# A change to a kernel

A Trainium2 kernel in raw Bass. Each change is traced through the code before it is run; then its result is given, and at the end why.

## The inputs

From the reference program:

~~~python
D_MODEL = 2048
BATCH = 1
SEQ = 256
DEPTH = 1
CTX_LEN = 256
GRID_W = 64
GLA_HEADS = 4
GLA_V_WIDTH = D_MODEL // 2
GLA_K_WIDTH = GLA_V_WIDTH // 2
GLA_HEAD_K = GLA_K_WIDTH // GLA_HEADS
GLA_HEAD_V = GLA_V_WIDTH // GLA_HEADS
GLA_GATE_RANK = 16
GLA_GATE_TEMP = 16.0
GLA_CHUNK = 64
HY_WIDTH = D_MODEL // 2
HY_EMB_DIM = 33
HY_FILTER_HIDDEN = 64
HY_N_INNER = 2
HY_FAST_DECAY = 0.3
HY_SLOW_DECAY = 1.5
HY_DECAY_TARGET = 1e-2
FFN_HIDDEN = ((8 * D_MODEL // 3 + 255) // 256) * 256
NORM_EPS = 1e-6
IN_SIZES = (GLA_K_WIDTH, GLA_K_WIDTH, GLA_V_WIDTH, GLA_GATE_RANK, GLA_GATE_RANK,
            GLA_V_WIDTH, 3 * HY_WIDTH, 2 * D_MODEL)
IN_WIDTH = sum(IN_SIZES)
IN_OFFSETS = tuple(sum(IN_SIZES[:i + 1]) for i in range(len(IN_SIZES) - 1))
CTX_COL_START = IN_SIZES[0]
CTX_COL_END = sum(IN_SIZES[:5])
kernel_name = "hybrid_gla_hyena_dit_layer"
~~~

The reference program's inputs, by name, type and shape:

~~~text
x: float32 [1, 256, 2048]
c: float32 [1, 2048]
ctx: float32 [1, 256, 2048]
c_ctx: float32 [2048]
w_ada: float32 [1, 2048, 12288]
b_ada: float32 [1, 12288]
norm_pre_mix: float32 [1, 2048]
norm_post_mix: float32 [1, 2048]
norm_pre_ffn: float32 [1, 2048]
norm_post_ffn: float32 [1, 2048]
w_in: float32 [1, 2048, 10272]
gla_wg_f: float32 [1, 16, 512]
gla_bg_f: float32 [1, 512]
gla_wg_b: float32 [1, 16, 512]
gla_bg_b: float32 [1, 512]
gla_norm: float32 [1, 256]
hy_short_w: float32 [1, 3, 3072]
hy_short_b: float32 [1, 3072]
hy_emb_w: float32 [1, 33, 64]
hy_emb_b: float32 [1, 64]
hy_mlp_w: float32 [1, 2, 64, 64]
hy_mlp_b: float32 [1, 2, 64]
hy_freq: float32 [1, 3, 64]
hy_out_w: float32 [1, 64, 2048]
hy_skip: float32 [1, 1024]
p_gla: float32 [1, 1024, 2048]
p_hy: float32 [1, 1024, 2048]
w_out: float32 [1, 2048, 2048]
ffn_gate: float32 [1, 2048, 5632]
ffn_up: float32 [1, 2048, 5632]
ffn_down: float32 [1, 5632, 2048]
~~~

## The kernel

This version passes the check below. Parts that the changes do not touch are left out, as marked.

~~~python
import math
from contextlib import ExitStack
import numpy as np
import concourse.bass as bass
from concourse import mybir
D, SEQ, CTX = 2048, 256, 256
HEADS, DK, DV, RANK = 4, 128, 256, 16
KW_, VW_ = HEADS * DK, HEADS * DV
CHUNK, TEMP = 64, 16.0
HY, EMB, HID = 1024, 33, 64
FFN = 5632
EPS = 1e-6
P = 128
KD = D // P
C_Q, C_K, C_V, C_LR = 0, KW_, 2 * KW_, 2 * KW_ + VW_
C_G = C_LR + 2 * RANK
C_ZH = C_G + VW_
C_MG = C_ZH + 3 * HY
K_ID, K_ONE, K_TRI, K_TRC, K_REL, K_FWD = 0, 128, 256, 640, 896, 1408
K_SEL = K_FWD + 1024
K_END = K_SEL + 32
def layer(nc, x, c, ctxt, c_ctx, w_ada, b_ada, n_pre_mix, n_post_mix, n_pre_ffn, n_post_ffn, w_in,
# ... lines 23 to 27 left out
    MUL, ADD, SUB = ALU.mult, ALU.add, ALU.subtract
    es = ExitStack()
    with es:
        def sem(name):
            return es.enter_context(nc.semaphore(name))
        KB = 1024
        O_RAW, O_HI, O_A2, O_ACC, O_GB = 0, 32 * KB, 48 * KB, 56 * KB, 64 * KB
        O_HX, O_RC, O_M, O_C = 72 * KB, 104 * KB, 136 * KB, 192 * KB
        O_COL = O_C + K_END * 4
# ... lines 37 to 40 left out
        es.enter_context(nc.sbuf_tensor("arena", [P, ARENA], u8))
        BASE = nc.sbuf_base - ARENA
        def at(name, off, shape, dt=f32):
            return nc.alloc_sbuf_tensor_at(name, shape, dt, offset=BASE + off)
# ... lines 45 to 51 left out
        hxc = at("hxc", O_HX, [P, 2, KD, 512], f32r)
        hx, hc = hxc[:, 0], hxc[:, 1]
        ada_raw = [at(f"ada_raw{i}", O_M + o * KB, [P, 4, 512]) for i, o in enumerate((0, 8, 48))]
        kvp = at("kvp", O_A2, [P, 12, 512])
        win = at("win", O_HX + 8 * KB, [P, 2, HY])
# ... lines 57 to 60 left out
        kk = at("kk", O_RC + 16 * KB, [P, 2, 2, HY])
        toks = at("toks", O_M + 16 * KB, [P, 4, D])
        outw = at("outw", O_RC + 24 * KB, [HID, D])
        modrow = at("modrow", O_EVC, [P, 512])
        lrq = at("lrq", O_EVC, [P, 512])
        lrw = at("lrw", O_C + K_TRI * 4, [P, KD, 32])
        hdn = at("hdn", O_C + K_TRI * 4 + 2048, [HID, 2, 256])
# ... lines 68 to 73 stand in the diff
        mlpw = at("mlpw", O_RAW + 5 * KB + 256, [HID, 2, HID])
        vrow1 = at("vrow1", O_RAW + 8 * KB, [P, P])
# ... lines 76 to 91 left out
        ssq = at("ssq", O_RC + 28 * KB, [P, HEADS, SEQ])
# ... lines 93 to 113 left out
        pa = at("pa", O_M + 38 * KB, [P, 2, SEQ])
# ... lines 115 to 126 left out
        cp = at("cp", O_C, [P, K_END])
        col1 = at("col1", O_COL, [P, P])
        col2 = at("col2", O_COL + 512, [P, 112])
        modc = at("modc", O_COL + 960, [P, 6, KD])
# ... lines 131 to 133 left out
        st = at("st", O_COL + 1472, [P, 40])
        eps = at("eps", O_COL + 1632, [P, 1])
# ... lines 136 to 145 left out
        ps = es.enter_context(nc.psum_tensor("ps", [P, 4096], f32))
        def bank(b, n=1):
            return ps[:, 512 * b:512 * (b + n)]
        def halves(b, part):
            return bank(b, 2).rearrange("p (t h n) -> p t h n", t=2, h=2)[:, :, part, :]
        kk_dram = nc.dram_tensor("kk_dram", [P, 4 * HY], f32, kind="Internal").ap()
# ... lines 152 to 158 stand in the diff
        ada_in = [sem(f"ada_in{i}") for i in range(3)]
        ada_mm, ada_rows = sem("ada_mm"), sem("ada_rows")
        ada_cols, ada_mod = sem("ada_cols"), sem("ada_mod")
# ... lines 162 to 169 stand in the diff
        hi_done, lo_done, mm_done = sem("hi_done"), sem("lo_done"), sem("mm_done")
        ev_act, ev_dve, gate_done = sem("ev_act"), sem("ev_dve"), sem("gate_done")
        x_sem = {e: sem(f"step_{e}") for e in "pda"}
        a2_in = [sem(f"a2_in{i}") for i in range(2)]
        a2_done = sem("a2_done")
        s_wgz, s_kks, s_kkl, s_inv = sem("s_wgz"), sem("s_kks"), sem("s_kkl"), sem("s_inv")
        s_row = [sem(f"s_row{i}") for i in range(4)]
        s_x1 = sem("s_x1")
        j_act, j_dve, j_pe = sem("j_act"), sem("j_dve"), sem("j_pe")
        j_cols, j_mod, j_x, w_half = sem("j_cols"), sem("j_mod"), sem("j_x"), sem("w_half")
        j_sum, j_xn, w_sq = sem("j_sum"), sem("j_xn"), sem("w_sq")
# ... lines 181 to 190 left out
        GROUPS = ([("q", i, 4) for i in range(2)] + [("g", i, 4) for i in range(4)]
# ... lines 192 to 194 left out
        UNITS = [(None, "kv", u % 3, u // 3, False) for u in range(NKV)]
# ... lines 196 to 201 left out
        N_GRP = {kind: [n for n, gr in enumerate(GROUPS) if gr[0] == kind] for kind, _, _ in GROUPS}
        def last_unit(n):
# ... lines 204 to 210 stand in the diff
            return 3 + u % 5 if u < NKV else u % RING
        def arrival(u):
# ... lines 213 to 215 left out
        def banks_of(n):
            kind, i, _ = GROUPS[n]
# ... lines 218 to 234 stand in the diff
        def steps_at(u):
            return [n for n, s in enumerate(STEPS) if s[2] == u]
        def upto(table, engine, n):
            return sum(engine in s[-1] for s in table[:n + 1])
        def enter_step(eng, me, table, sems, n):
            order = table[n][-1]
            k = order.index(me)
            for e in (order[:k] if k else "pda"):
                v = upto(table, e, n if k else n - 1)
# ... lines 244 to 254 stand in the diff
        START += [("sine", i, "pda") for i in range(3)]
# ... lines 256 to 269 stand in the diff
            w3 = w_in.rearrange("(k p) n -> p k n", p=P)
            if kind == "kv":
                return w3[:, 2 * q:2 * q + 2, C_K + 512 * i:C_K + 512 * (i + 1)], 2
            if kind in ("q", "g", "zh", "mg"):
                c0 = {"q": C_Q, "g": C_G, "zh": C_ZH, "mg": C_MG}[kind] + 256 * i
# ... lines 275 to 280 left out
        def _(sp):
            for v, r0, nr in ((c, 0, 16), (c_ctx, 16, 16)):
                sp.dma_start(vrow1[r0:r0 + nr, :], v.rearrange("a (r n) -> (a r) n", n=P)
# ... lines 284 to 296 stand in the diff
                    sp.wait_ge(ada_mm, n - 2)
                for c_ in range(2):
                    sp.dma_start(ada_raw[n % 3][:, :, 256 * c_:256 * (c_ + 1)],
                                 ada[:, 4 * (n % 4):4 * (n % 4) + 4, c_,
                                     256 * (n // 4):256 * (n // 4 + 1)]).then_inc(ada_in[n % 3], 16)
            def weight_load(uu):
                if NKV <= uu < NKV + 3:
                    sp.wait_ge(a2_done, 32)
                    sp.wait_ge(ada_cols, NB)
                elif NKV + 3 <= uu < NKV + RING:
                    unit_done(sp, max(u for u in range(NKV) if slot_of(u) == uu - NKV))
                elif uu >= NKV + RING:
                    unit_done(sp, uu - RING)
                elif uu >= 5:
                    unit_done(sp, uu - 5)
                srcw, kt_n = unit_source(uu)
                dst = raw[:, slot_of(uu), :].rearrange("p (k n) -> p k n", k=kt_n)
                sp.dma_start(dst, srcw).then_inc(arrival(uu)[0], 16)
            for n in range(3):
                ada_load(n)
# ... lines 317 to 331 stand in the diff
                weight_load(uu)
            gate3 = w_gate.rearrange("(k p) n -> p k n", p=P)
            up3 = w_up.rearrange("(k p) n -> p k n", p=P)
            with sp.Fori(0, NG // 2) as it:
                for j in range(16):
                    w3 = (gate3, up3)[j // 4 % 2]
                    sp.wait_ge(mm_done, it * 16 + (NM + j - RING + 1))
# ... lines 339 to 342 left out
            with sp.Fori(0, FFN // P // 4) as it:
                for j in range(8):
                    sp.wait_ge(mm_done, it * 8 + (NM + NF + j - RING + 1))
# ... lines 346 to 349 left out
            for t in range(2):
                for hh in range(2):
                    sp.wait_ge(e_dve, 1 + 2 * t + hh)
                    sp.dma_start(out[P * t:P * (t + 1), 1024 * hh:1024 * (hh + 1)],
                                 yo[:, t, 1024 * hh:1024 * (hh + 1)]).then_inc(s_out, 16)
# ... lines 355 to 363 stand in the diff
                    pool.wait_ge(a2_done, a - 1)
                r = a % 32
                if a < 32:
                    c0, k, dst = 3 * D + 1024 * (a // 16), a % 16, a2k[:, a % 2, :]
                else:
# ... lines 369 to 379 stand in the diff
            pool.wait_ge(s_zero, 4)
# ... lines 381 to 398 stand in the diff
                a2_load(a)
            pool.wait_ge(ev_dve, N_GRP["w"][0])
# ... lines 401 to 404 left out
            pool.dma_start(grow[:], b_ada[:, 5 * D:6 * D].broadcast_to([P, D])).then_inc(s_row[2], 16)
# ... lines 406 to 408 left out
            pool.dma_start(acc[:], n_post_ffn.broadcast_to([P, D])).then_inc(s_row[3], 16)
        @block.scalar
        def _(act):
            mine = [0]
            def link(ins):
                mine[0] += 1
                ins.then_inc(c_act, 1)
                act.wait_ge(c_act, mine[0])
# ... lines 417 to 426 left out
            def start_step(name, i=0):
                enter_step(act, "a", START, t_sem, startno(name, i))
                done = t_sem["a"]
                if name == "turn":
                    act.wait_ge(s_zero, 3)
                    nc.scalar.activation(cs, col1[:, 0:2 * KD].rearrange("p (a k) -> p a k", a=2),
                                         ACT.Silu).then_inc(done, 1)
# ... lines 434 to 442 stand in the diff
                    unit_done(act, uu - 4)
                nc.scalar.activation(hi[:, uu % 4, :], raw[:, slot_of(uu), :], ACT.Copy
                                     ).then_inc(hi_done, 1)
            def rows(b):
                act.wait_ge(ada_mm, 4 * b + 4)
# ... lines 448 to 490 stand in the diff
                    spectrum(4)
                if b < NB - 1:
                    rows(b + 1)
                    if b == 2:
# ... lines 495 to 501 stand in the diff
                    spectrum(7)
            def evac(n):
# ... lines 504 to 525 left out
            def step(n):
# ... lines 527 to 545 left out
                elif name == "cum":
# ... lines 547 to 549 left out
                    nc.scalar.activation(em[:].rearrange("p a b n -> p (a b) n"), r, ACT.Exp,
                                         scale=-1.0).then_inc(done, 1)
                elif name == "mix":
                    nc.scalar.activation(ot[:, 2 * i:2 * i + 2, :],
                                         bank(0).rearrange("p (e n) -> p e n", e=2), ACT.Copy)
                    nc.scalar.activation(o2[:], bank(0).rearrange("p (e n) -> p e n", e=2),
# ... lines 556 to 563 stand in the diff
            for uu in range(NKV + 3, NM):
                cut_high(uu)
# ... lines 566 to 580 left out
            def root(dst, src, part):
                return nc.scalar.activation(st[:, dst:dst + 1], st[:, src:src + 1], ACT.Sqrt,
                                            bias=part, scale=1.0 / D)
# ... lines 584 to 675 left out
        def _(dve):
            mine = [0]
            V = nc.vector
            def link(ins):
                mine[0] += 1
                ins.then_inc(c_dve, 1)
                dve.wait_ge(c_dve, mine[0])
# ... lines 683 to 685 left out
            def start_step(name, i=0):
                enter_step(dve, "d", START, t_sem, startno(name, i))
                done = t_sem["d"]
                if name == "turn":
                    if i == 0:
# ... lines 691 to 697 left out
                        link(ins)
                    else:
# ... lines 700 to 706 stand in the diff
                                         MUL, ADD))
                    link(V.tensor_scalar(hdt[:, 1, :], hdt[:, 1, :], -big, None, ADD))
# ... lines 709 to 716 left out
            def filter_part(m):
                i, cols = m // 4, slice(512 * (m // 2 % 2), 512 * (m // 2 % 2 + 1))
                if m == 0:
                    dve.wait_ge(s_win, 32)
                dve.wait_ge(flt_pe, m + 1)
                ins = V.tensor_tensor((filt_f, filt_b)[m % 2][:, cols], bank(7), win[:, i, cols], MUL)
                if m % 2 == 0:
                    ins.then_inc(flt_dve, 1)
                    return
                link(ins)
                if m == 1 or m == 3:
                    link(V.memset(filt_b[0:1, cols], 0.0))
                V.tensor_tensor(filt_e[:, i, cols], filt_f[:, cols], filt_b[:, cols], ADD)
                V.tensor_tensor(filt_o[:, i, cols], filt_f[:, cols], filt_b[:, cols], SUB
                                ).then_inc(flt_dve, 1)
            def a2(a):
                r = a % 32
                dve.wait_ge(a2_in[a % 2], 16 * (a // 2 + 1))
                if a < 32:
                    k, src, dst = a % 16, a2k[:, a % 2, :], acck[:]
                    if a == 16:
                        dve.wait_ge(ada_cols, 5)
                else:
# ... lines 740 to 746 stand in the diff
                        dve.wait_ge(j_cols, 1)
                if k == 0:
                    V.tensor_scalar(dst, src, cs[:, 0, 0:1], None, MUL).then_inc(a2_done, 1)
                else:
# ... lines 751 to 761 stand in the diff
                kt_ = slice(2 * b, 2 * b + 2)
                if b in (4, 7):
                    k0 = 8 * (b // 7)
                    V.tensor_tensor(modc[:, 5, k0:k0 + 8], bank(6)[:, 16:24],
                                    col1[:, B_SH2 + k0:B_SH2 + k0 + 8], ADD)
                V.tensor_tensor(modc[:, 2:4, kt_], m[:, 0], modb[:, 0, :, kt_], ADD)
# ... lines 768 to 793 stand in the diff
                        (vl, vc)[s_][:, t, 512 * (g_ - 1):512 * g_]
                V.tensor_tensor(dst, bank(idx % 4), part, ADD).then_inc(kv_ev, 1)
            def cut_low(uu):
                V.tensor_tensor(lo[:, slot_of(uu), :], raw[:, slot_of(uu), :],
                                hi[:, uu % 4, :].bitcast(f32), SUB).then_inc(lo_done, 1)
            def unit_low(uu):
                dve.wait_ge(hi_done, uu + 1)
# ... lines 801 to 836 stand in the diff
                dve.wait_ge(ev_act, n + 1)
# ... lines 838 to 841 left out
                elif kind in ("g", "mg"):
                    if kind == "g":
                        dve.wait_ge(x_sem["p"], upto(STEPS, "p", stepno("ctxs")))
                    dst = (g if kind == "g" else mg)[:, 2 * i:2 * i + 2]
                    V.tensor_tensor(dst, halves(b, 0), evc[:], ADD).then_inc(ev_dve, 1)
                elif kind == "zh":
                    link(V.tensor_tensor(evc[:], halves(b, 0), evc[:], ADD))
                    part, tile0 = i // 4, 2 * (i % 4)
                    dst = (x0[:, tile0:tile0 + 2], u_[:, tile0:tile0 + 2], zc[:])[part]
# ... lines 851 to 1107 left out
            def finish_tile(t):
# ... lines 1109 to 1116 left out
                for half in range(2):
                    cols = slice(1024 * half, 1024 * (half + 1))
# ... lines 1119 to 1132 left out
        def _(pe):
            mm, turn = nc.tensor.matmul, nc.tensor.transpose
            def start_step(name, i=0):
# ... lines 1136 to 1142 stand in the diff
                    pe.wait_ge(s_vec, 16 * 7)
                    turn(bank(5)[:, 0:112], vrow2[:], ident[0:112, 0:112]).then_inc(done, 1)
# ... lines 1145 to 1151 stand in the diff
                    pe.wait_ge(t_sem["a"], upto(START, "a", startno("sine", 2)))
                else:
                    pe.wait_ge(flt_dve, m)
                i, c0 = m // 4, HY * (m % 2) + 512 * (m // 2 % 2)
                mm(bank(7), hdn[:, 0, P * i:P * (i + 1)], outw[:, c0:c0 + 512], start=True, stop=True
                   ).then_inc(flt_pe, 1)
            def spectrum(m):
                if m == 0:
                    pe.wait_ge(s_fwd, 16)
                    pe.wait_ge(flt_dve, 8)
# ... lines 1162 to 1164 left out
                src = (filt_e, filt_o)[k]
# ... lines 1166 to 1169 left out
            def ada_unit(n):
                pe.wait_ge(ada_in[n % 3], 32 * (n // 3 + 1))
                if n >= 4 and n % 4 == 0:
                    pe.wait_ge(ada_mod, n // 4)
                for q in range(4):
                    ins = mm(bank(6)[32 * q:32 * q + 32, :], csp[:, 4 * (n % 4) + q, :],
                             ada_raw[n % 3][:, q, :], start=(n % 4 == 0), stop=(n % 4 == 3),
                             tile_position=(0, 32 * q))
                ins.then_inc(ada_mm, 1)
            def columns(b):
                pe.wait_ge(ada_rows, b + 1)
                for r in range(4):
                    ins = mm(bank(6)[:, 2 * r:2 * r + 2], modrow[:, P * r:P * (r + 1)], sel[:, 0:2],
                             start=True, stop=True)
                if b in (4, 7):
                    pe.wait_ge(a2_done, 16 * (1 + b // 7))
                    for j in range(8):
# ... lines 1187 to 1197 stand in the diff
            def rank_products(m):
# ... lines 1199 to 1205 stand in the diff
                             lrw[:, k, :], toks[:, :, P * k:P * (k + 1)], start=(m == 0),
                             stop=(m == 3), tile_position=(0, 32 * q))
# ... lines 1208 to 1212 left out
            def token_products(b, feat, t, k, uu, c0, first, last):
                h_, l_ = feat[:, k, P * t:P * (t + 1)], feat[:, k, 256 + P * t:256 + P * (t + 1)]
                w_h, w_l = hi[:, uu % 4, c0:c0 + 512], lo[:, slot_of(uu), c0:c0 + 512]
                mm(bank(b), h_, w_h, start=first, stop=False)
# ... lines 1217 to 1233 stand in the diff
                n, kind, i, q, _ = UNITS[uu]
                b = banks_of(n)
                if q == 0:
# ... lines 1237 to 1239 left out
                    if kind == "p" and i == 0:
                        for e in "pda":
                            if e != "p":
                                pe.wait_ge(x_sem[e], upto(STEPS, e, stepno("red")))
# ... lines 1244 to 1250 left out
                elif kind == "p":
                    feat, bb = (ohl, b) if q < 2 else (yhl, b + 2)
# ... lines 1253 to 1265 left out
            def step(n):
                name, i, _, order = STEPS[n]
# ... lines 1268 to 1274 stand in the diff
                    for q in range(4):
                        ins = mm(bank(q), ones, acc[:, 512 * q:512 * (q + 1)], start=True, stop=True)
# ... lines 1277 to 1283 left out
                elif name == "ctxw":
                    pe.wait_ge(s_tri, 16)
                    for d in range(2):
                        for t in range(2):
                            far = 1 - t if (t == 0) == (d == 0) else None
                            cols = slice(512 * d, 512 * (d + 1))
# ... lines 1290 to 1385 left out
            def head_squares():
                for e in range(2):
                    ins = mm(bank(3)[:, 0:SEQ], ones, o2[:, e, :], start=(e == 0), stop=(e == 1))
                return ins
# ... lines 1390 to 1405 stand in the diff
                    if b == NB - 1:
                        ins.then_inc(mm_done, NKV)
                for idx in range(12):
                    kv_piece(b, idx)
# ... lines 1410 to 1415 stand in the diff
                        else:
                            columns(b + 1)
# ... lines 1418 to 1559 left out
    win = np.exp(-tt * deltas[None, :]).astype(f)
# ... lines 1561 to 1592 left out
~~~

## The check

Each version is built for the chip and then run in the instruction-level simulator with its race detector on. The run must end, and the outputs must be finite and agree with the reference within bounds. A version can fail by a data race, a semaphore race, a deadlock, NaN or inf, wrong values, a read of memory that it has not written, or a refusal by the build. The simulator fills memory that was never written with NaN and refuses most reads of bytes that still belong to an earlier tile.

## Change 1, to the kernel above

~~~diff
--- before.py
+++ after.py
@@ -68,6 +68,7 @@
         a2k = at("a2k", O_RAW, [P, 2, 1024])
         acck = at("acck", O_RAW + 8 * KB, [P, 1024])
         junk = at("junk", O_GB, [P, D])
+        junkc = at("junkc", O_HX + 16 * KB, [P, D])
         hdt = at("hdt", O_RAW, [HID, 4, 256])
         ztile = at("ztile", O_RAW + 4 * KB, [EMB, 256])
         embw = at("embw", O_RAW + 5 * KB, [EMB, HID])
@@ -152,7 +153,7 @@
         s_emb, s_fwd = sem("s_emb"), sem("s_fwd")
         s_vec = sem("s_vec")
         s_zero = sem("s_zero")
-        s_x, s_ctx = sem("s_x"), sem("s_ctx")
+        s_x, s_ctx = sem("s_x"), [sem(f"s_ctx{i}") for i in range(2)]
         s_rms, s_norm = sem("s_rms"), sem("s_norm")
         s_lrw, s_tri = sem("s_lrw"), sem("s_tri")
         s_win = sem("s_win")
@@ -162,8 +163,8 @@
         turned, evt_done, hx_done = sem("turned"), sem("evt_done"), sem("hx_done")
         flt_pe, flt_dve = sem("flt_pe"), sem("flt_dve")
         spec_pe, spec_act = sem("spec_pe"), sem("spec_act")
-        kv_pe, kv_ev = sem("kv_pe"), sem("kv_ev")
-        s_id, s_vec1 = sem("s_id"), sem("s_vec1")
+        kv_pe, kv_ev, kv_ev0 = sem("kv_pe"), sem("kv_ev"), sem("kv_ev0")
+        s_id, s_vec0, s_vec1 = sem("s_id"), sem("s_vec0"), sem("s_vec1")
         t_sem = {e: sem(f"start_{e}") for e in "pda"}
         kvw_in = [sem(f"kvw_in{i}") for i in range(5)]
         w_in_s = [sem(f"w_in{i}") for i in range(RING)]
@@ -204,7 +205,7 @@
             return NKV + sum(cnt for _, _, cnt in GROUPS[:n + 1]) - 1
         def unit_done(eng, u):
             if u < NKV:
-                eng.wait_ge(kv_pe, 4 * (u + 1))
+                eng.wait_ge(kv_pe, 4 * (u + 1) if u >= 3 else 8 + 2 * u)
             else:
                 eng.wait_ge(mm_done, u + 1)
         def slot_of(u):
@@ -218,17 +219,18 @@
             if kind in ("p", "w"):
                 return 4 * (i % 2)
             return 4 + 2 * (n % 2)
-        STEPS = [("lrsum", 0, 25, "apd"), ("decay", 1, 30, "pad"), ("ctxw", 0, 32, "pad"),
-                 ("ctxs", 0, 34, "pa"), ("decay", 0, 37, "pad"), ("kstate", 0, 39, "pad"),
-                 ("kturn", 0, 41, "pad")]
+        STEPS = [("lrsum", 0, 25, "apd"), ("decay", 1, 27, "pad"), ("ctxw", 0, 32, "pad"),
+                 ("ctxs", 0, 35, "pa"), ("decay", 0, 37, "pad"), ("kstate", 0, 42, "pad"),
+                 ("kturn", 0, 44, "pad")]
         for h in range(HEADS):
-            STEPS += [("cum", h, 43 + 8 * h, "pad"), ("score", h, 46 + 8 * h, "pd"),
-                      ("mix", h, 49 + 8 * h, "pa")]
-        STEPS += [("sumsq", 0, 76, "pda"), ("onorm", 0, 78, "d"), ("onorm", 1, 80, "d"),
-                  ("onorm", 2, 82, "d"), ("onorm", 3, 84, "d"), ("uturn", 0, 87, "pa")]
-        STEPS += [("dft", i, 93 + 5 * i, "pd") for i in range(4)]
-        STEPS += [("idft", 0, 114, "pd"), ("idft", 1, 118, "pd"), ("red", 0, 121, "pd"),
-                  ("cut", 0, 124, "d"), ("row", 0, 127, "d"), ("cut", 1, 133, "d")]
+            STEPS += [("cum", h, 46 + 8 * h, "pad"), ("score", h, 49 + 8 * h, "pd"),
+                      ("mix", h, 52 + 8 * h, "pa")]
+        STEPS += [("sumsq", 0, 79, "pda"), ("onorm", 0, 81, "d"), ("gsilu", 0, 82, "a"),
+                  ("onorm", 1, 83, "d"), ("gsilu", 1, 84, "a"), ("onorm", 2, 85, "d"),
+                  ("onorm", 3, 87, "d"), ("uturn", 0, 90, "pa")]
+        STEPS += [("dft", i, 96 + 5 * i, "pd") for i in range(4)]
+        STEPS += [("idft", 0, 117, "pd"), ("idft", 1, 121, "pd"), ("red", 0, 124, "pd"),
+                  ("cut", 0, 127, "d"), ("row", 0, 130, "d"), ("cut", 1, 136, "d")]
         PLACE = {(0, 0): 0, (0, 2): 1, (1, 1): 2, (1, 2): 3, (0, 1): 4, (1, 0): 5}
         def stepno(name, i=0):
             return next(n for n, s in enumerate(STEPS) if s[:2] == (name, i))
@@ -244,11 +246,11 @@
                 if v and (k or e != me):
                     eng.wait_ge(sems[e], v)
         A2_CHUNK = [3, 2, 4, 5]
-        A2_KV = [(5, 7), (3, 7, 11), (0, 2, 4, 6, 9, 11), (0, 2, 3, 4, 6, 11), (0, 2, 3, 4, 6, 11),
-                 (0, 2, 3, 4, 6, 11), (0, 2, 3), ()]
-        A2_AT = ([28 + int(2.4 * a) for a in range(24)] + [96 + 2 * a for a in range(8)]
-                 + [131 + 2 * a for a in range(14)] + [160 + 6 * a for a in range(5)]
-                 + [193 + 2 * a for a in range(13)])
+        A2_KV = [(), (3, 7, 9), (0, 2, 4, 6, 10), (0, 2, 3, 4, 5, 6, 10, 11), (0, 2, 3, 4, 6, 11),
+                 (0, 2, 3, 4, 6, 11), (0, 2, 3, 6), ()]
+        A2_AT = ([28 + int(2.4 * a) for a in range(19)] + [99 + 2 * a for a in range(13)]
+                 + [134 + 2 * a for a in range(13)] + [160 + 6 * a for a in range(5)]
+                 + [198 + int(1.6 * a) for a in range(14)])
         def a2_at(u):
             return [32 + a for a, v in enumerate(A2_AT) if v == u]
         START = [("turn", 0, "pda"), ("turn", 1, "pd")]
@@ -256,14 +258,25 @@
         def startno(name, i=0):
             return next(n for n, s in enumerate(START) if s[:2] == (name, i))
         NB = 8
-        AFTER = [{1: "a", 3: "at", 5: "a", 8: "a", 9: "c"}, {0: "a", 1: "at", 3: "a", 6: "a", 8: "c"}]
-        AFTER += [{0: "a", 1: "at", 2: "a", 5: "a", 7: "c"} for _ in range(NB - 3)] + [{}]
-        MOD_AT = [9, 8] + [7] * (NB - 3)
-        FILT_AFTER = [{1: 0, 4: 1, 7: 2, 10: 3}, {0: 4, 2: 5, 4: 6, 6: 7}] + [{}] * (NB - 2)
-        SPEC_AFTER = {0: 0, 1: 1, 2: 2, 3: 3, 4: 4, 6: 5, 8: 6, 10: 7}
+        AFTER = [{1: "a", 4: "x", 5: "a", 7: "at", 8: "a", 9: "c"},
+                 {0: "a", 1: "at", 3: "a", 5: "a", 7: "c", 10: "a"}]
+        AFTER += [{0: "a", 1: "t", 3: "a", 5: "a", 7: "c", 10: "a"} for _ in range(NB - 4)]
+        AFTER += [{0: "a", 1: "t", 3: "a", 5: "a", 7: "c"}, {}]
+        MOD_AT = 7
+        FILT_AFTER = [{6: 0, 8: 1, 10: 2, 11: 3}, {0: 4, 2: 5, 4: 6, 6: 7}] + [{}] * (NB - 2)
+        SPEC_AFTER = {0: 0, 1: 1, 2: 2, 3: 3, 4: 4, 6: 5, 8: 6, 9: 7}
         LR_BEFORE = {3: 0, 4: 1, 5: 2, 7: 3}
         def nth_unit(b, idx):
-            return 4 * (b + 1) + sum(AFTER[b].get(i, "").count("a") for i in range(idx))
+            return 4 * (b + 1) + (b > 1) + sum(AFTER[b].get(i, "").count("a") for i in range(idx))
+        def piece(b, idx):
+            if b:
+                return idx // 4, idx // 2 % 2, idx % 2
+            return idx // 2 % 3, idx // 6, idx % 2
+        def parts_out(eng, n):
+            if n <= 12:
+                eng.wait_ge(kv_ev0, n)
+            else:
+                eng.wait_ge(kv_ev, n - 12)
         block = es.enter_context(nc.Block())
         def unit_source(u):
             n, kind, i, q, last = UNITS[u]
@@ -284,13 +297,7 @@
                              ).then_inc(s_vec1, 16)
             for c0, c1 in ((K_ID, K_ONE + P), (K_SEL, K_END)):
                 sp.dma_start(cp[:, c0:c1], k_pack[:, c0:c1]).then_inc(s_id, 16)
-            for v, r0, nr in ((b_ada[:, 0:2 * D], 32, 32), (b_ada[:, 3 * D:5 * D], 64, 32),
-                              (n_pre_mix, 96, 16), (n_pre_ffn, 112, 16)):
-                sp.dma_start(vrow1[r0:r0 + nr, :], v.rearrange("a (r n) -> (a r) n", n=P)
-                             ).then_inc(s_vec1, 16)
-            for t0, t, landed in ((0, x, s_x), (2, ctxt, s_ctx)):
-                sp.dma_start(toks[:, t0:t0 + 2, :], t.rearrange("(t p) n -> p t n", p=P)
-                             ).then_inc(landed, 16)
+            sp.dma_start(toks[:, 0:2, :], x.rearrange("(t p) n -> p t n", p=P)).then_inc(s_x, 16)
             ada = w_ada[:, 0:2 * D].rearrange("(k p) (c n) -> p k c n", p=P, c=2)
             def ada_load(n):
                 if n >= 3:
@@ -317,15 +324,22 @@
             weight_load(0)
             ada_load(3)
             weight_load(1)
+            for t in range(2):
+                sp.dma_start(toks[:, 2 + t, :], ctxt[P * t:P * (t + 1), :]).then_inc(s_ctx[t], 16)
             weight_load(2)
             for b in range(NB - 1):
                 for n in range(3):
                     ada_load(4 * b + 4 + n)
-                for g_ in range(2):
-                    weight_load(3 * b + 3 + g_)
+                    if b == 0 and n == 1:
+                        sp.dma_start(outw[:], out_w).then_inc(s_win, 16)
+                weight_load(3 * b + 3)
+                if b == 0:
+                    sp.dma_start(win[:], k_win.rearrange("(t p) n -> p t n", p=P)
+                                 ).then_inc(s_win, 16)
                 ada_load(4 * b + 7)
+                weight_load(3 * b + 4)
                 weight_load(3 * b + 5)
-                if b == 0:
+                if b == 1:
                     sp.dma_start(lrw[:], w_in.rearrange("(k p) n -> p k n", p=P)
                                  [:, :, C_LR:C_LR + 2 * RANK]).then_inc(s_lrw, 16)
             for uu in range(NKV, NM):
@@ -355,9 +369,10 @@
             sp.wait_ge(s_out, 64)
         @block.gpsimd
         def _(pool):
-            pool.dma_start(outw[:], out_w).then_inc(s_win, 16)
-            pool.dma_start(win[:], k_win.rearrange("(t p) n -> p t n", p=P)).then_inc(s_win, 16)
-            pool.dma_start(cp[:, K_FWD:K_SEL], k_pack[:, K_FWD:K_SEL]).then_inc(s_fwd, 16)
+            for v, r0, nr in ((b_ada[:, 0:2 * D], 32, 32), (b_ada[:, 3 * D:5 * D], 64, 32),
+                              (n_pre_mix, 96, 16), (n_pre_ffn, 112, 16)):
+                pool.dma_start(vrow1[r0:r0 + nr, :], v.rearrange("a (r n) -> (a r) n", n=P)
+                               ).then_inc(s_vec0, 16)
             ada = w_ada.rearrange("(k p) n -> p k n", p=P)
             def a2_load(a):
                 if a >= 2:
@@ -369,11 +384,18 @@
                     c0, k, dst = D * A2_CHUNK[a // 32] + 1024 * (r % 2), r // 2, a2raw[:, a % 2, :]
                 pool.dma_start(dst, ada[:, k, c0:c0 + 1024]).then_inc(a2_in[a % 2], 16)
             pool.wait_ge(t_sem["a"], upto(START, "a", startno("sine", 2)))
-            for a in range(13):
+            pool.wait_ge(kv_pe, 12)
+            pool.dma_start(cp[:, K_FWD:K_SEL], k_pack[:, K_FWD:K_SEL]).then_inc(s_fwd, 16)
+            kk_half = kk[:].rearrange("p a b n -> p a (b n)")
+            for a in range(6):
+                a2_load(a)
+            pool.wait_ge(spec_act, 4)
+            pool.dma_start(kk_dram[:, 0:2 * HY], kk_half[:, 0]).then_inc(s_kks, 16)
+            for a in range(6, 9):
                 a2_load(a)
             pool.wait_ge(spec_act, 8)
-            pool.dma_start(kk_dram, kk[:].rearrange("p a b n -> p (a b n)")).then_inc(s_kks, 16)
-            for a in range(13, 32):
+            pool.dma_start(kk_dram[:, 2 * HY:4 * HY], kk_half[:, 1]).then_inc(s_kks, 16)
+            for a in range(9, 32):
                 a2_load(a)
             pool.wait_ge(kv_pe, 12 * (NB - 1) + 1)
             pool.dma_start(cp[:, K_TRI:K_FWD], k_pack[:, K_TRI:K_FWD]).then_inc(s_tri, 16)
@@ -381,18 +403,20 @@
             for dst, srcw in ((wgz[0:RANK, 0:KW_], wg_f), (wgz[RANK:2 * RANK, KW_:2 * KW_], wg_b),
                               (wgz[32:33, 0:KW_], bg_f), (wgz[32:33, KW_:2 * KW_], bg_b)):
                 pool.dma_start(dst, srcw).then_inc(s_wgz, 16)
-            pool.wait_ge(kv_ev, 12 * NB)
-            for a in range(32, 56):
+            pool.wait_ge(kv_ev, 12 * (NB - 1))
+            for a in range(32, 51):
                 a2_load(a)
             for e in "pda":
                 pool.wait_ge(x_sem[e], upto(STEPS, e, stepno("onorm", 3)))
-            pool.wait_ge(s_kks, 16)
+            pool.wait_ge(s_kks, 32)
             pool.dma_start(kk2[:].rearrange("p a b n -> p (a b n)"), kk_dram).then_inc(s_kkl, 16)
             pool.dma_start(inv[:], k_inv.rearrange("k p n -> p k n")).then_inc(s_inv, 16)
-            for a in range(56, 64):
+            for a in range(51, 59):
                 a2_load(a)
             pool.wait_ge(x_sem["d"], upto(STEPS, "d", stepno("dft", 3)))
             pool.dma_start(grow[:], b_ada[:, 2 * D:3 * D].broadcast_to([P, D])).then_inc(s_row[0], 16)
+            for a in range(59, 64):
+                a2_load(a)
             pool.wait_ge(x_sem["p"], upto(STEPS, "p", stepno("red")))
             pool.dma_start(acc[:], n_post_mix.broadcast_to([P, D])).then_inc(s_row[1], 16)
             for a in range(64, 84):
@@ -434,9 +458,22 @@
                 else:
                     nc.scalar.activation(hdn[:, i % 2, :], hdt[:, 3, :], ACT.Sin).then_inc(done, 1)
             def square(t):
-                act.wait_ge(s_ctx if t >= 2 else s_x, 16)
-                link(nc.scalar.activation(junk[:], toks[:, t, :], ACT.Square,
+                if t < 2:
+                    act.wait_ge(s_x, 16)
+                else:
+                    act.wait_ge(s_ctx[t - 2], 16)
+                link(nc.scalar.activation((junk if t < 2 else junkc)[:], toks[:, t, :], ACT.Square,
                                           accum_out=st[:, t:t + 1]))
+            def rms(s_):
+                nc.scalar.activation(st[:, 4 + 2 * s_:6 + 2 * s_], st[:, 2 * s_:2 * s_ + 2], ACT.Sqrt,
+                                     bias=eps[:, 0:1], scale=1.0 / D).then_inc(s_rms, 1)
+            def ready(func):
+                nc.scalar.activation(st[:, 39:40], eps[:, 0:1], func)
+            def kv_copy(idx):
+                g_, s_, t = piece(0, idx)
+                act.wait_ge(kv_pe, idx + 1)
+                nc.scalar.activation(kvp[:, 11 - (4 * g_ + 2 * s_ + t), :], bank(idx % 4), ACT.Copy
+                                     ).then_inc(kv_ev0, 1)
             def cut_high(uu):
                 act.wait_ge(*arrival(uu))
                 if uu >= 4:
@@ -448,43 +485,76 @@
                 if b:
                     act.wait_ge(ada_cols, b)
                 nc.scalar.activation(modrow[:], bank(6), ACT.Copy).then_inc(ada_rows, 1)
+            def affine(k, s_, dst):
+                return nc.scalar.activation(
+                    dst.rearrange("p (t n) -> p t n", t=2) if dst.ndim == 2 else dst,
+                    bank(4 + k % 2)[:, 256 * s_:256 * (s_ + 1)].rearrange("p (t n) -> p t n", t=2),
+                    ACT.Identity, bias=modc[:, 2 + s_, k:k + 1], scale=modc[:, s_, k:k + 1])
+            def first_modulate(k, s_):
+                act.wait_ge(turned, 2 * s_ + k + 1)
+                act.wait_ge(ada_mod, 1)
+                affine(k, s_, toks[:, 2 * s_:2 * s_ + 2, P * k:P * (k + 1)]).then_inc(evt_done, 1)
             def modulate(k):
-                act.wait_ge(turned, k + 1)
+                act.wait_ge(turned, k + 3)
                 act.wait_ge(ada_mod, k // 2 + 1)
+                if k == 4:
+                    act.wait_ge(flt_dve, 8)
+                if k == 8:
+                    act.wait_ge(s_kks, 32)
                 for s_ in range(2):
-                    ins = nc.scalar.activation(
-                        toks[:, 2 * s_:2 * s_ + 2, P * k:P * (k + 1)],
-                        bank(4 + k % 2)[:, 256 * s_:256 * (s_ + 1)].rearrange("p (t n) -> p t n", t=2),
-                        ACT.Identity, bias=modc[:, 2 + s_, k:k + 1], scale=modc[:, s_, k:k + 1])
+                    affine(k, s_, toks[:, 2 * s_:2 * s_ + 2, P * k:P * (k + 1)])
+                    ins = affine(k, s_, hxc[:, s_, k, 0:256])
                 ins.then_inc(evt_done, 1)
             def spectrum(m):
                 act.wait_ge(spec_pe, m + 1)
                 i, k, half = m // 4, m // 2 % 2, m % 2
                 nc.scalar.activation(kk[:, i, k, 512 * half:512 * (half + 1)], bank(7), ACT.Copy
                                      ).then_inc(spec_act, 1)
+            act.wait_ge(s_zero, 2)
+            ready(ACT.Silu)
             start_step("turn")
             square(0)
             square(1)
+            rms(0)
+            ready(ACT.Sin)
             start_step("sine", 0)
-            square(2)
-            square(3)
-            start_step("sine", 1)
-            nc.scalar.activation(st[:, 4:8], st[:, 0:4], ACT.Sqrt, bias=eps[:, 0:1],
-                                 scale=1.0 / D).then_inc(s_rms, 1)
-            start_step("sine", 2)
             cut_high(0)
             rows(0)
-            modulate(0)
-            modulate(1)
+            start_step("sine", 1)
             cut_high(1)
+            first_modulate(0, 0)
+            first_modulate(1, 0)
+            square(2)
+            kv_copy(0)
+            square(3)
             cut_high(2)
-            for b in range(NB):
+            rms(1)
+            for idx in (1, 2, 3):
+                kv_copy(idx)
+            first_modulate(0, 1)
+            first_modulate(1, 1)
+            start_step("sine", 2)
+            for idx in (4, 5):
+                kv_copy(idx)
+            cut_high(3)
+            for idx in (6, 7):
+                kv_copy(idx)
+            cut_high(4)
+            kv_copy(8)
+            rows(1)
+            kv_copy(9)
+            modulate(2)
+            modulate(3)
+            kv_copy(10)
+            cut_high(5)
+            kv_copy(11)
+            for b in range(1, NB):
                 cut_high(3 * b + 3)
                 if b == 2:
                     for m in range(3):
                         spectrum(m)
                 cut_high(3 * b + 4)
-                if b in (0, NB - 1):
+                if b == NB - 1:
                     cut_high(3 * b + 5)
                 if b == 2:
                     spectrum(3)
@@ -495,7 +565,6 @@
                         spectrum(5)
                     modulate(2 * b + 2)
                     modulate(2 * b + 3)
-                if 0 < b < NB - 1:
                     cut_high(3 * b + 5)
                 if b == 2:
                     spectrum(6)
@@ -556,8 +625,11 @@
                                          ACT.Square).then_inc(done, 1)
                 elif name == "sumsq":
                     act.wait_ge(ev_dve, N_GRP["g"][-1] + 1)
-                    nc.scalar.activation(ssq[:], ssq[:], ACT.Sqrt, bias=eps[:, 0:1], scale=1.0 / DV)
-                    nc.scalar.activation(g[:], g[:], ACT.Silu).then_inc(done, 1)
+                    nc.scalar.activation(ssq[:], ssq[:], ACT.Sqrt, bias=eps[:, 0:1], scale=1.0 / DV
+                                         ).then_inc(done, 1)
+                elif name == "gsilu":
+                    part = g[:, 4 * i:4 * i + 4]
+                    nc.scalar.activation(part, part, ACT.Silu).then_inc(done, 1)
                 elif name == "uturn":
                     nc.scalar.activation(ut[:].rearrange("p a n -> p (a n)"), bank(0, 4), ACT.Copy
                                          ).then_inc(done, 1)
@@ -700,7 +772,7 @@
                         V.tensor_copy(col2[:], bank(5)[:, 0:112]).then_inc(done, 1)
                 elif name == "sine":
                     big = 1.5 * 2.0 ** 23
-                    link(V.tensor_scalar(hdt[:, 0, :], ps[0:HID, 2048:2304],
+                    link(V.tensor_scalar(hdt[:, 0, :], bank(7)[0:HID, 0:256],
                                          col2[0:HID, L_B + i:L_B + i + 1],
                                          col2[0:HID, L_F + i:L_F + i + 1], ADD, MUL))
                     link(V.tensor_scalar(hdt[:, 1, :], hdt[:, 0, :], 1.0 / (2.0 * math.pi), big,
@@ -740,7 +812,7 @@
                     k, src = r // 2, a2raw[:, a % 2, :]
                     dst = acc[:, 1024 * (r % 2):1024 * (r % 2 + 1)]
                     if r < 2 and a < 64:
-                        dve.wait_ge(kv_ev, 12 * NB)
+                        dve.wait_ge(kv_ev, 12 * (NB - 1))
                     elif r < 2 and a < 96:
                         dve.wait_ge(x_sem["d"], upto(STEPS, "d", stepno("row")))
                     elif r < 2:
@@ -751,11 +823,14 @@
                     dve.wait_ge(a2_done, a if a < 32 else a - 1)
                     V.scalar_tensor_tensor(dst, src, cs[:, 0, k:k + 1], dst, MUL, ADD
                                            ).then_inc(a2_done, 1)
-            def normalize(cols):
-                for t in range(4):
+            def normalize(s_, cols):
+                for t in (2 * s_, 2 * s_ + 1):
                     ins = V.tensor_scalar(toks[:, t, cols], toks[:, t, cols], st[:, 8 + t:9 + t],
                                           None, MUL)
                 ins.then_inc(s_norm, 1)
+            def inverse(s_):
+                dve.wait_ge(s_rms, s_ + 1)
+                link(V.reciprocal(st[:, 8 + 2 * s_:10 + 2 * s_], st[:, 4 + 2 * s_:6 + 2 * s_]))
             def columns(b):
                 dve.wait_ge(ada_cols, b + 1)
                 m = bank(6)[:, 0:8].rearrange("p (h k v) -> p h v k", h=2, v=2)
@@ -768,26 +843,28 @@
                 link(V.tensor_tensor(modc[:, 0:2, kt_], m[:, 1], modb[:, 1, :, kt_], ADD))
                 V.tensor_tensor(modc[:, 0:2, kt_], modc[:, 0:2, kt_], modb[:, 2, :, kt_], MUL
                                 ).then_inc(ada_mod, 1)
+            def first_features(k, s_):
+                dve.wait_ge(evt_done, 2 * s_ + k + 1)
+                src = toks[:, 2 * s_:2 * s_ + 2, P * k:P * (k + 1)]
+                high, low = (hxc[:, s_, k, c0:c0 + 256].rearrange("p (t n) -> p t n", t=2)
+                             for c0 in (0, 256))
+                link(V.tensor_copy(high, src))
+                V.tensor_tensor(low, src, high.bitcast(f32), SUB).then_inc(hx_done, 1)
             def features(k):
-                dve.wait_ge(evt_done, k + 1)
-                if k == 4:
-                    dve.wait_ge(flt_dve, 8)
-                if k == 8:
-                    dve.wait_ge(s_kks, 16)
+                dve.wait_ge(evt_done, k + 3)
                 src = toks[:, :, P * k:P * (k + 1)].rearrange("p (s t) n -> p s t n", s=2)
                 high, low = (hxc[:, :, k, c0:c0 + 256].rearrange("p s (t n) -> p s t n", t=2)
                              for c0 in (0, 256))
-                link(V.tensor_copy(high, src))
                 V.tensor_tensor(low, src, high.bitcast(f32), SUB).then_inc(hx_done, 1)
             def kv_evac(b, idx):
                 p = 12 * b + idx
-                g_, s_, t = idx // 4, idx // 2 % 2, idx % 2
+                g_, s_, t = piece(b, idx)
                 part = kvp[:, 11 - idx, :]
                 dve.wait_ge(kv_pe, p + 1)
-                if b == 0:
-                    V.tensor_copy(part, bank(idx % 4)).then_inc(kv_ev, 1)
-                    return
-                dve.wait_ge(kv_ev, p - 11)
+                if b > 1:
+                    dve.wait_ge(kv_ev, p - 23)
+                elif idx == 0:
+                    dve.wait_ge(kv_ev0, 12)
                 dst = part
                 if b == NB - 1:
                     dst = (kl, kc)[s_][:, t, :] if g_ == 0 else \
@@ -801,36 +878,51 @@
                 cut_low(uu)
             start_step("turn", 0)
             start_step("turn", 1)
-            for i in range(3):
-                start_step("sine", i)
-            dve.wait_ge(s_rms, 1)
-            link(V.reciprocal(st[:, 8:12], st[:, 4:8]))
-            normalize(slice(0, 256))
+            start_step("sine", 0)
+            inverse(0)
+            normalize(0, slice(0, 256))
+            start_step("sine", 1)
             unit_low(0)
-            normalize(slice(256, D))
             columns(0)
-            features(0)
-            features(1)
+            first_features(0, 0)
+            first_features(1, 0)
             unit_low(1)
-            for b in range(NB):
+            start_step("sine", 2)
+            unit_low(2)
+            inverse(1)
+            normalize(1, slice(0, 256))
+            normalize(0, slice(256, D))
+            first_features(0, 1)
+            first_features(1, 1)
+            normalize(1, slice(256, D))
+            unit_low(3)
+            filter_part(0)
+            filter_part(1)
+            columns(1)
+            filter_part(2)
+            features(2)
+            features(3)
+            unit_low(4)
+            filter_part(3)
+            for b in range(1, NB):
                 for idx in range(12):
                     kv_evac(b, idx)
+                    if b == 1 and idx == 0:
+                        unit_low(5)
                     if idx in FILT_AFTER[b]:
                         filter_part(FILT_AFTER[b][idx])
-                    if b == 0 and idx == 1:
-                        unit_low(2)
                     if b == NB - 1 and idx == 1:
-                        dve.wait_ge(kv_ev, 12 * b + 2)
+                        dve.wait_ge(kv_ev, 12 * (b - 1) + 2)
                         V.memset(wgz[:], 0.0).then_inc(s_zero, 1)
-                    if idx in ((3, 6, 8) if b == 0 else (1, 5, 10)):
+                    if idx in (1, 5, 10):
                         unit_low(3 * b + 3 + idx // 4)
                     if idx in A2_KV[b]:
                         a2(sum(len(x_) for x_ in A2_KV[:b]) + A2_KV[b].index(idx))
                     if b < NB - 1:
-                        if idx == MOD_AT[b]:
+                        if idx == MOD_AT:
                             columns(b + 1)
-                        if idx in (MOD_AT[b] + 1, MOD_AT[b] + 2):
-                            features(2 * b + 1 + idx - MOD_AT[b])
+                        if idx in (MOD_AT + 1, MOD_AT + 2):
+                            features(2 * b + 1 + idx - MOD_AT)
             def evac(n):
                 kind, i, cnt = GROUPS[n]
                 b = banks_of(n)
@@ -1136,7 +1228,8 @@
                 enter_step(pe, "p", START, t_sem, startno(name, i))
                 done = t_sem["p"]
                 if name == "turn" and i == 0:
-                    pe.wait_ge(s_vec1, 16 * 6)
+                    pe.wait_ge(s_vec0, 16 * 4)
+                    pe.wait_ge(s_vec1, 16 * 2)
                     pe.wait_ge(s_id, 32)
                     turn(bank(4)[:, 0:P], vrow1[:], ident).then_inc(done, 1)
                 elif name == "turn":
@@ -1145,7 +1238,7 @@
                 elif name == "sine":
                     pe.wait_ge(s_emb, 48)
                     w, v = (embw[:], ztile[:]) if i == 0 else (mlpw[:, i - 1, :], hdn[:, (i - 1) % 2, :])
-                    mm(ps[0:HID, 2048:2304], w, v, start=True, stop=True).then_inc(done, 1)
+                    mm(bank(7)[0:HID, 0:256], w, v, start=True, stop=True).then_inc(done, 1)
             def filter_part(m):
                 if m == 0:
                     pe.wait_ge(s_win, 32)
@@ -1187,11 +1280,15 @@
                         ins = mm(bank(6)[:, 16 + j:17 + j], acck[:, P * j:P * (j + 1)], ones[:, 0:1],
                                  start=True, stop=True)
                 ins.then_inc(ada_cols, 1)
-            def turn_tokens(k):
-                pe.wait_ge(s_norm, 1 if k < 2 else 2)
+            def turn_tokens(k, tiles=range(4)):
                 if k >= 2:
-                    pe.wait_ge(evt_done, k - 1)
-                for t in range(4):
+                    pe.wait_ge(s_norm, 4)
+                    pe.wait_ge(evt_done, k + 1)
+                else:
+                    pe.wait_ge(s_norm, 1 + tiles[0] // 2)
+                    if tiles[0]:
+                        pe.wait_ge(evt_done, k + 1)
+                for t in tiles:
                     ins = turn(bank(4 + k % 2)[:, P * t:P * (t + 1)], toks[:, t, P * k:P * (k + 1)],
                                ident)
                 ins.then_inc(turned, 1)
@@ -1199,7 +1296,7 @@
                 if m == 0:
                     pe.wait_ge(spec_act, 8)
                     pe.wait_ge(s_lrw, 16)
-                pe.wait_ge(evt_done, 4 * m + 4)
+                pe.wait_ge(evt_done, 4 * m + 6)
                 for q in range(4):
                     k = 4 * m + q
                     ins = mm(bank(7)[32 * q:32 * q + 32, :].rearrange("p (t n) -> p t n", t=4),
@@ -1217,17 +1314,17 @@
                 mm(bank(b), h_, w_l, start=False, stop=False)
                 return mm(bank(b), l_, w_h, start=False, stop=last)
             def kv_piece(b, idx):
-                p, uu = 12 * b + idx, 3 * b + idx // 4
-                feat, t = (hx, hc)[idx // 2 % 2], idx % 2
-                if idx == 0:
-                    pe.wait_ge(hx_done, 2 * b + 1)
-                if idx % 4 == 0:
+                g_, s_, t = piece(b, idx)
+                p, uu, feat = 12 * b + idx, 3 * b + g_, (hx, hc)[s_]
+                if t == 0 and (s_ == 0 if b == 0 else idx % 4 == 0):
                     pe.wait_ge(lo_done, uu + 1)
                 if p >= 4:
-                    pe.wait_ge(kv_ev, p - 3)
+                    parts_out(pe, p - 3)
                 for kq in range(2):
-                    if idx == 0 and kq:
-                        pe.wait_ge(hx_done, 2 * b + 2)
+                    if b == 0 and idx % 6 == 0:
+                        pe.wait_ge(hx_done, idx // 3 + kq + 1)
+                    elif idx == 0:
+                        pe.wait_ge(hx_done, 2 * b + kq + 3)
                     ins = token_products(idx % 4, feat, t, 2 * b + kq, uu, 512 * kq, kq == 0, kq == 1)
                 ins.then_inc(kv_pe, 1)
             def unit(uu):
@@ -1268,7 +1365,7 @@
                 enter_step(pe, "p", STEPS, x_sem, n)
                 done = x_sem["p"]
                 if name == "lrsum":
-                    pe.wait_ge(kv_ev, 12 * NB)
+                    pe.wait_ge(kv_ev, 12 * (NB - 1))
                     ins = mm(bank(0)[0:32, :], sel, lrq[:], start=True, stop=True)
                 elif name == "red":
                     pe.wait_ge(a2_done, 64)
@@ -1390,16 +1487,15 @@
             start_step("turn", 0)
             start_step("turn", 1)
             start_step("sine", 0)
+            pe.wait_ge(t_sem["a"], 1)
+            for n in range(3):
+                ada_unit(n)
             start_step("sine", 1)
-            pe.wait_ge(t_sem["a"], 1)
-            ada_unit(0)
-            start_step("sine", 2)
-            ada_unit(1)
-            ada_unit(2)
-            turn_tokens(0)
-            turn_tokens(1)
+            turn_tokens(0, range(2))
+            turn_tokens(1, range(2))
             ada_unit(3)
             columns(0)
+            start_step("sine", 2)
             for b in range(NB):
                 if b in LR_BEFORE:
                     ins = rank_products(LR_BEFORE[b])
@@ -1410,6 +1506,9 @@
                     for what in AFTER[b].get(idx, ""):
                         if what == "a":
                             ada_unit(nth_unit(b, idx))
+                        elif what == "x":
+                            turn_tokens(0, range(2, 4))
+                            turn_tokens(1, range(2, 4))
                         elif what == "t":
                             turn_tokens(2 * b + 2)
                             turn_tokens(2 * b + 3)
~~~

### Trace

1. The hunks, in order.
 - `junkc` is added at O_HX+16KB.
 - `s_ctx` is split in two; `kv_ev0` and `s_vec0` are added.
 - `unit_done` gets `8 + 2 * u` for u<3.
 - STEPS are renumbered, with `gsilu` added.
 - A2_KV and A2_AT are rewritten.
 - AFTER, MOD_AT, FILT_AFTER, SPEC_AFTER, `nth_unit`, `piece` and `parts_out` change.
 - sp: vector loads move to pool, tokens are split, and `outw`, `win`, `lrw` move.
 - pool: K_FWD load moves, the kk store is halved, and a2 ranges change.
 - act: square/rms/ready, kv_copy for block 0, modulate also writes `hxc`.
 - dve: normalize/inverse per stream, first_features, kv_evac from block 1.
 - pe: sine in bank 7, turn_tokens by halves, kv_piece order, kv_ev counts.

2. Does the block-0 piece order match the release counts? `piece(0, idx)` gives g = idx//2%3, s = idx//6. Unit 0 is used at idx 0,1,6,7, unit 1 at 2,3,8,9, unit 2 at 4,5,10,11. The last uses bring `kv_pe` to 8, 10 and 12, exactly `8 + 2 * u`. Unit 3 gives 16, as the old formula does.

3. PSUM banks 0-3: `parts_out(pe, p - 3)`. For p=4 the wait is kv_ev0>=1; for p=15 it is kv_ev0>=12; for p=16 it is kv_ev>=1, which is dve's first piece (p=12). At p=95 it is kv_ev>=80. Total kv_ev is 84 = `12 * (NB - 1)`. kvp WAW/RAW: block 1 waits kv_ev0 12 at idx 0; at p=24 the wait is kv_ev 1, the same part's previous writer. The counts agree.

4. Token turns. `turned` runs 1..4 for the halves, then k+3. `evt_done` runs the same way, and `turn_tokens(k)` waits evt_done k+1, which is modulate(k-2), the last reader of the bank. The second half of bank 4 waits evt_done 1, so PE does not write while act reads there. `s_norm` has four increments, and k>=2 waits for 4. `hx_done` for block b is 2b+3 and 2b+4, against features(2b), features(2b+1). rank_products waits 4m+6; m=3 gives 18, the total. All match.

5. `junk` covers kvp parts 8..11. kv_copy(0) writes part 11 on act after both linked squares. `junkc` is bytes 88..96 KB, hxc stream 0, k=8..11. Act's own modulate(8) comes much later and has waits; dve's filter_part(0) is behind PE's wait for sine 2 on act, which follows square(3). The places of the filter buffers are left out, yet this chain covers them either way.

6. `ready` reads `eps` after `s_zero` 2, while the turn waits for 3. The three early memsets are left out, so whether eps is among the first two cannot be read here. Column 39 of st exists, since st is 40 wide.

7. Startup ordering. Act: cut_high(0), rows(0) need ada_mm 4; PE reaches ada_unit(3) after sine 1's matmul, which needs only act's sine 0. Then kv_copy(0) needs hx_done 1,2 from dve, whose inputs evt_done 1,2 come from act before that copy. PE's "x" after idx 4 needs s_norm 2, hence rms(1), hence kv_copy(0). PE idx 5 needs kv_ev0 2, and act's first_modulate(0,1) follows copies 1..3, all computed. columns(1) after idx 9 needs rows(1), after kv_copy(8), available. Block 0 moves through.

8. `outw` and `win` on sp: both increments to s_win, the waits take the full 32. win is issued after ada_load(6), which waits ada_mm 4, long met. The kk store halves: spec_act 4 is i=0, spec_act 8 is i=1; modulate(8) waits s_kks 32. Pool reaches the second store after load 8, which waits a2_done 7; dve's a2(6) is at b=2 idx 6. That is reached.

9. ada units: b=0 gives 4,5,6,7; b=1 gives 8..11, then 12 at idx 10 after columns(2); b=2 gives 13,14,15, then 16; b=6 gives 29,30,31. ada_unit(12) waits ada_mod 3, which dve gives at b=1 idx 7. This is consistent.

10. Now the a2 schedule against columns. PE's `columns(b)` holds `if b in (4, 7): pe.wait_ge(a2_done, 16 * (1 + b // 7))` before its `ins.then_inc(ada_cols, 1)`. Dve's `columns(b)` begins `dve.wait_ge(ada_cols, b + 1)` and runs in the loop at `idx == MOD_AT`, 7, with argument b+1. So columns(4) runs in b=3 at idx 7. How many a2 calls has dve issued by then?
 - Old table: 2 + 3 + 6 = 11, plus idx 0,2,3,4,6 of b=3, which makes 16.
 - New table: `()` 0, `(3, 7, 9)` 3, `(0, 2, 4, 6, 10)` 5, so 8 before b=3. In b=3 the tuple is `(0, 2, 3, 4, 5, 6, 10, 11)`, of which idx 0,2,3,4,5,6 come before 7. That is 14.
 - a2(14) and a2(15) come at idx 10 and 11.

 Each a2 increments a2_done once, and only dve executes them.

11. Follow it. Dve at b=3 idx 7 waits ada_cols>=5. Ada_cols has received columns(0..3), so 4. PE after idx 7 of b=3 (AFTER[3] has `7: "c"`) stands at a2_done>=16 with the value 14. The two missing increments are behind dve's wait in its own stream. No other printed line increments ada_cols or a2_done. Neither engine moves; act then stops at evacuation-dependent waits, and sp and pool follow.

12. Is the second group affected? Before columns(7), at b=6 idx 7: 16+6+6 = 28, plus `(0, 2, 3, 6)` gives 32. That one would be met; the fault is limited to block 3.

13. Other late places: a2 ranges 32-51, 51-59, 59-64 cover all. `gsilu` 0 and 1 cover g's two halves of four; onorm's use of them lies in left-out code. None of these is reached.

14. Weighing: the cycle in step 11 is fixed by program order and holds on every schedule. The eps question of step 6 is open but unsupported by any printed line. Races ahead of block 3 were closed by counts. The forecast is a hang with dve waiting on ada_cols 5 and PE waiting on a2_done 16.

Verdict before the run: it deadlocks (chance of passing: 4 in 100).

### Result

The version deadlocked.

~~~text
DeadlockException: Deadlock detected!
simulate(): machine quiescent with 41 timeline(s) still parked — deadlock:
  core 0 I-1364: parked on SemWait { wait: SyncWait { sync_type: semaphore, id: 118, ant_name: Some("ada_mod"), wait_mode: sem_ge_imm, wait_value: Some(5), wait_reg: None }, receive_overhead_ns: 4 }
  core 0 I-247: parked on SemWait { wait: SyncWait { sync_type: semaphore, id: 115, ant_name: Some("ada_mm"), wait_mode: sem_ge_imm, wait_value: Some(21), wait_reg: None }, receive_overhead_ns: 0 }
  core 0 I-2968: parked on SemWait { wait: SyncWait { sync_type: semaphore, id: 117, ant_name: Some("ada_cols"), wait_mode: sem_ge_imm, wait_value: Some(5), wait_reg: None }, receive_overhead_ns: 7 }
  core 0 I-5720: parked on SemWait { wait: SyncWait { sync_type: semaphore, id: 159, ant_name: Some("a2_done"), wait_mode: sem_ge_imm, wait_value: Some(16), wait_reg: None }, receive_overhead_ns: 29 }
[cut]
~~~

## Trying a fix

Steps 10 and 11 found it: the parked `a2_done` 16 is PE's `columns(4)`, `ada_cols` 5 is dve's, and the waits on `ada_mod` 5 and `ada_mm` 21 are downstream. All sixteen products must precede dve's `columns(4)`, so block 3's last two must move earlier.

~~~diff
--- before.py
+++ after.py
@@ -247,5 +247,5 @@
                     eng.wait_ge(sems[e], v)
         A2_CHUNK = [3, 2, 4, 5]
-        A2_KV = [(), (3, 7, 9), (0, 2, 4, 6, 10), (0, 2, 3, 4, 5, 6, 10, 11), (0, 2, 3, 4, 6, 11),
+        A2_KV = [(), (3, 7, 9), (0, 2, 4, 6, 10), (0, 1, 2, 3, 4, 5, 6, 7), (0, 2, 3, 4, 6, 11),
                  (0, 2, 3, 4, 6, 11), (0, 2, 3, 6), ()]
         A2_AT = ([28 + int(2.4 * a) for a in range(19)] + [99 + 2 * a for a in range(13)]
~~~

Dve runs `a2` before `columns` at `idx` 7, so `a2_done` reaches 3 + 5 + 8 = 16 first. Load 9 needs only `spec_act` 8, from block 2. The total stays 32, so `columns(7)` remains met. The risk is a later fault hidden so far, chiefly `onorm` 0 standing before `gsilu` 0, whose use of `g` is left out, or `eps`. The counts printed after block 3 agree. Chance of passing: 83 in 100.

The patched version passed the check.

The run confirms that sixteen calls before `columns(4)` break the cycle (not run on a chip). The patch cures the fault. It gives up the placing of two products after `columns(4)`, at `idx` 10 and 11. "must move earlier" holds while `columns(4)` keeps its place, but not only within block 3: two entries moved from block 3 to block 2 would also bring the count to sixteen in time (not run). "Load 9 needs only `spec_act` 8" is false: `a2_load(9)` also waits for `a2_done` 8.

## Why change 1 failed

The rule comes from the code: a wait must not need an increment that comes later in the stream of an engine waiting on its result. Before the change, the old table placed the sixteenth call at `idx` 6 of block 3, ahead of `MOD_AT`. The same waits would hang a chip. The Trainium skill's page on debugging hangs names unsatisfiable semaphore waits as a cause (not run).

The trace in hindsight. Step 10 decided it, and its counts of 14 and 16 hold.

Step 4 is false: "which is modulate(k-2)" fails for k=2 and 3, where `evt_done` 3 and 4 come from `first_modulate(0, 1)` and `first_modulate(1, 1)`.

Step 11 is false: "act then stops at evacuation-dependent waits"; the message shows `ada_mod` 5, likely act's `modulate(8)`, which DVE's `columns(4)` would supply.

Steps 6 and 13 rested on left-out lines for the `eps` memset and `onorm`. The patched version leaves both alone and passes, so the simulator raises no fault there. The trace named no second fault.

To carry over. When a table of when one engine issues its work is re-timed, count the increments issued before each point where that engine waits on a peer, and compare the count with the threshold the peer needs first; a correct total (32 here) does not show this.
